# A gated linear attention layer, a retention layer and a final norm

A Trainium2 kernel in Tile, and a series of changes to it. Each change is traced through the code, then its result is given.

The kernel runs 256 tokens of width 2048 through a gated linear attention layer and a retention layer, then applies a final norm. Weights stream from HBM in sub-blocks of two 128-row tiles. ScalarE and VectorE split each sub-block into `hi` and `lo` halves, and TensorE adds three products per tile into PSUM tiles, mostly of the tags `acc0` to `acc3`; some column pairs are merged into a scheme with fewer products. `_plan` fixes the order of the sub-blocks, and `next_weights` hands them out by position, splitting `LOOK` ahead. Side work such as norms and transposes sits in generators that the matmul loops advance, and the framework derives semaphores and slot releases from the tracked accesses.

## The inputs

The reference program's inputs, by name, type and shape:

~~~text
x: float32 [1, 256, 2048]
positions: int32 [1, 256]
gla_norm: float32 [1, 2048]
gla_w_in: float32 [1, 2048, 10240]
gla_w_a1: float32 [1, 2048, 16]
gla_w_a2: float32 [1, 16, 1024]
gla_b_a: float32 [1, 1024]
gla_head_g: float32 [1, 4096]
gla_w_out: float32 [1, 4096, 2048]
ret_norm: float32 [1, 2048]
ret_w_in: float32 [1, 2048, 12288]
ret_gn_g: float32 [1, 4096]
ret_gn_b: float32 [1, 4096]
ret_w_out: float32 [1, 4096, 2048]
final_norm: float32 [2048]
~~~

## The kernel

This version passes the check below. Parts that the changes do not touch are left out, as marked.

~~~python
from collections import deque
from contextlib import ExitStack
import numpy as np
import concourse.bass as bass
import concourse.tile as tile
from concourse import mybir
from concourse._compat import with_exitstack
F32 = mybir.dt.float32
F32R = mybir.dt.float32r
BF16 = mybir.dt.bfloat16
I32 = mybir.dt.int32
AF = mybir.ActivationFunctionType
ALU = mybir.AluOpType
P = 128
SEQ = 256
D = 2048
EPS = 1e-6
NKT = D // P
GW = 512
SUB = 2
NSUB = NKT // SUB
QK = 4
LOOK = 3
DMA_LOOK = 6
NRAW = 8
GLA_H, RET_H, HK = 4, 8, 256
LEVELS = [1, 2, 4, 8, 16, 32, 64]
SCALE = 1.0 / 16.0
TWO_PI = 2.0 * np.pi
# ... lines 30 to 39 left out
MAGIC = 1.5 * 2.0**23
PI_F32 = float(np.nextafter(np.float32(np.pi), np.float32(0)))
S_GN, S_HG, S_RN, S_BA, S_IF = 0, 16, 48, 64, 72
S_N = 73
S_HEAD = 16
WARM = 10
SPARE = {"lc": ("ao", "rqk", "rv", "rg", "ro"), "qk": ("ao", "ro")}
def _spare(load):
    return [NRAW + n for n, kinds in enumerate(SPARE.values()) if load[0][0] in kinds]
def _plan():
    loads, subs = [], []
    def load(gid, j):
        loads.append((gid, j))
        return len(loads) - 1
    def use(c, pre=None, post=()):
        subs.append((c, pre, post))
    def plain(gid, js=range(NSUB)):
        for j in js:
            use(load(gid, j))
    def pair(g, v, q=None, order=None):
        order = (order or UNIT).split()
        x = [load(g, 0), load(g, 1)] if order[0] == "P1" else []
        z = []
        later = max(("P3", "P6"), key=order.index)
        for n, tok in enumerate(order):
            kind, i = tok[0], tok[1:]
            if kind in "qvg":
                plain({"q": q, "v": v, "g": g}[kind], [int(i)])
            elif tok == "z":
                z += [load(v, 2), load(v, 3)]
            elif tok == "P2":
                plain(g, [2, 3])
            else:
                if tok == "P1" and not x:
                    x += [load(g, 0), load(g, 1)]
                for j in range(2):
                    post = []
                    if tok == later:
                        post.append((z[j], (v, j)))
                    if tok == "P1":
                        post.append((x[j], (v, j)))
                    if tok == "P6":
                        post.append((x[j], (g, 2 + j)))
                    use(z[j] if tok in ("P3", "P7") else x[j], z[j] if tok == "P6" else None, post)
    def out_cols_of(name, half, cut, joint):
        for c in (0, 2):
            cols = [(name, half, c + n) for n in range(2)]
            if joint[c // 2]:
                pair(cols[1], cols[0])
                continue
            late = [range(NSUB)] if c or not cut else [range(cut), range(cut, NSUB)]
            for js in late:
                for x in cols:
                    plain(x, js)
    for half in range(2):
        for h in (2 * half, 2 * half + 1):
            plain(("aqk", h))
            for g in (2 * h, 2 * h + 1):
                if g in JOINT["a"]:
                    pair(("ag", g), ("av", g))
                else:
                    plain(("av", g))
                    plain(("ag", g))
        out_cols_of("ao", half, 0, JOINT["ao", half])
    for half in range(2):
        for h in range(4 * half, 4 * half + 4):
            pair(("rg", h), ("rv", h), ("rqk", h), ret_order(h))
        if half == 0:
            out_cols_of("ro", half, CUT, JOINT["ro", half])
    col = [("ro", 1, c) for c in range(4)]
    plain(col[0], range(CUT))
    plain(col[3], range(HEAD))
    plain(col[0], range(CUT, NSUB))
    pair(col[2], col[1])
    plain(col[3], range(HEAD, NSUB))
    places = {k: n for n, k in enumerate(loads)}
    for _, _, post in subs:
        for _, k in post:
            places.setdefault(k, len(places))
    last = {}
    for i, (c, pre, post) in enumerate(subs):
        last[c] = i
# ... lines 122 to 125 left out
    for c in range(len(loads)):
        b = min([*range(NRAW), *_spare(loads[c])], key=lambda n: free[n])
        buf.append(b)
        free[b] = last[c]
    return loads, subs, places, last, buf
UNIT = "P1 v4 z P3 v5 P5 v6 P6 P2 v7 P7 g4 g5 P8 g6 g7"
MIXED = "q0 q1 P1 q2 q3 q4 z P5 q5 P6 q6 q7 P2 P3 v4 v5 v6 P7 v7 g4 g5 P8 g6 g7"
WHOLE = " ".join(f"q{j}" for j in range(NSUB)) + " " + UNIT
def ret_order(h):
    return MIXED if h % 4 else WHOLE
CUT = 6
HEAD = 4
EARLY = 2
JOINT = {
    "a": (5, 7),
    ("ao", 0): (True, True),
    ("ao", 1): (False, True),
    ("ro", 0): (False, True),
    ("ro", 1): (False, False),
}
@with_exitstack
# ... lines 147 to 164 left out
):
    nc = tc.nc
    pool = lambda name, bufs, **kw: ctx.enter_context(tc.tile_pool(name=name, bufs=bufs, **kw))
# ... lines 168 to 186 left out
    def const(shape, name, dtype=F32):
        return one.tile(shape, dtype, tag=name, name=name)
    loads, subs, places, last_use, bufs = _plan()
    raws, splits = {}, {}
    emitted = {"raw": 0, "sub": 0}
    held = {}
    added = set()
    slots = deque(range(4))
    cur = {}
    last0 = len(subs) - (NSUB - HEAD)
    def acc(n, name, shape=(P, GW), which=None):
        out = []
        for i in range(n):
            k = slots[0] if which is None else which[i]
            if which is None:
                slots.rotate(-1)
            out.append(acc_p.tile(list(shape), F32, tag=f"acc{k}", name=f"{name}{i}"))
        return out
    def block(key):
        return w_all[places[key]].rearrange("p (k n) -> p k n", n=GW)
    def emit_raw(parts=1):
        c = emitted["raw"]
        if bufs[c] < NRAW:
            t = raw_p.tile([P, SUB, GW], F32, tag=f"raw{bufs[c]}", name=f"raw{c}")
        else:
            t = t4_p.tile([P, SUB, GW], F32, tag=list(SPARE)[bufs[c] - NRAW], name=f"raw{c}", bufs=1)
# ... lines 213 to 217 left out
        def load(k, n=1):
            sl = slice(k * step, (k + n) * step)
            nc.sync.dma_start(t[:, sl, :], src[:, sl, :])
# ... lines 221 to 231 left out
    def split_tiles(i):
        if i < last0:
            hi = hi_p.tile([P, SUB, GW], F32R, tag="hi", name=f"hi{i}")
            lo = lo_p.tile([P, SUB, GW], F32R, tag="lo", name=f"lo{i}")
            return hi, lo
        j = i - last0
        hi = xhl[:, j * SUB : (j + 1) * SUB].rearrange("p k a t -> p k (a t)")
        return hi, t4_p.tile([P, SUB, GW], F32R, tag="t4", name=f"tail{j}")
    def emit_split(pieces=1, between=None):
        i = emitted["sub"]
        c, pre, post = subs[i]
        emit_raws(c)
        src = raws[c]
        for n in range(i + 1, min(i + 1 + EARLY, len(subs))):
            at, by = subs[n][:2]
            if by is not None and n not in added:
                added.add(n)
                nc.vector.tensor_tensor(raws[at], raws[at], raws[by], ALU.add)
        hi, lo = split_tiles(i)
        step = SUB // pieces
        for k in range(pieces):
            sl = slice(k * step, (k + 1) * step)
            a = nc.scalar.activation(hi[:, sl], src[:, sl], AF.Copy)
            b = nc.vector.tensor_tensor(lo[:, sl], src[:, sl], hi[:, sl].bitcast(F32), ALU.subtract)
            if i >= last0 - 4:
                keep(a)
                keep(b)
            if i == 0:
                first(a, b)
                if k == 0:
                    between()
        splits[i] = (hi, lo)
        emitted["sub"] += 1
        for n, key in post:
            nc.gpsimd.dma_start(raws[n], block(key), accum_op=ALU.add)
        emit_raws(c)
    state = {"sub": 0}
    side = deque()
    def advance(n=1):
        for _ in range(n):
            while side:
                try:
                    next(side[0])
                    break
                except StopIteration:
                    side.popleft()
    def drain_side():
        while side:
            advance()
    def next_weights():
        i = state["sub"]
        while emitted["sub"] <= min(i + LOOK, len(subs) - 1):
            emit_split(2 if emitted["sub"] == 1 else 1)
        state["sub"] += 1
        return splits.pop(i)
    def mm3(ps, lhs, kt, t, hi, lo, q, begin=0, end=NKT):
        xh = lhs[:, kt, 0, t * P : (t + 1) * P]
        xl = lhs[:, kt, 1, t * P : (t + 1) * P]
        pin = keep if begin else lambda x: x
        pin(mm(ps, xh, hi[:, q, :], start=kt == begin, stop=False))
        pin(mm(ps, xh, lo[:, q, :], start=False, stop=False))
        pin(mm(ps, xl, hi[:, q, :], start=False, stop=kt == end - 1))
    def group_x(lhs, name, hook=None, deadline=None):
        ps = acc(2, f"{name}_ps")
        steps_x(ps, lhs, range(NSUB), hook, deadline)
        return ps
    def steps_x(ps, lhs, js, hook=None, deadline=None, end=NSUB):
        for j in js:
            if j == deadline:
                drain_side()
            hi, lo = next_weights()
            for q in range(SUB):
                for t in range(2):
                    mm3(ps[t], lhs, j * SUB + q, t, hi, lo, q, end=end * SUB)
            if hook is not None:
                hook(j)
            advance()
    def step_w(rhs, ps, j, given=True, early=False):
        hi, lo = next_weights()
        last = j == NSUB - 1
        order = [(q, c) for q in range(SUB) for c in range(4)]
# ... lines 313 to 341 left out
    def evac_w(ps, dst, name):
        tmp = t4_p.tile([P, 4, SEQ], F32, tag="t4", name=f"{name}_h2")
# ... lines 344 to 350 left out
    def three(ps, xh, xl, hi, lo, q, stop):
        start, again = id(ps) not in begun, {"skip_group_check": id(ps) in closed}
        begun.add(id(ps))
        pin = keep if cur.get("pin") else lambda x: x
        pin(mm(ps, xh, hi[:, q, :], start=start, stop=False, **again))
        pin(mm(ps, xh, lo[:, q, :], start=False, stop=False, **again))
        pin(mm(ps, xl, hi[:, q, :], start=False, stop=stop, **again))
        if stop:
            closed.add(id(ps))
    def product(ps, left, stop=False):
        for j in range(2):
            hi, lo = next_weights()
            for q in range(SUB):
                k = j * SUB + q
                three(ps, left(k, 0), left(k, 1), hi, lo, q, stop and k == QK - 1)
    def direct(lhs, ps, j, stop=False):
        hi, lo = next_weights()
        for t in range(2):
            cols = slice(t * P, (t + 1) * P)
            for q in range(SUB):
                kt = j * SUB + q
                three(ps[t], lhs[:, kt, 0, cols], lhs[:, kt, 1, cols], hi, lo, q, stop and q == SUB - 1)
    def sums_in_rs(name):
        s = rs_p.tile([P, 4, QK, 2, P], F32R, tag="rs", name=name)
        cur["s_whole"] = s
        return lambda n: s[:, 2 * n : 2 * n + 2]
    def sums_in_v(name):
        return lambda n: v_p.tile([P, 2, QK, 2, P], F32R, tag="v", name=f"{name}{n}")
    def make_sums(lhs, name, where):
        s = cur["s"] = [None] * 4
        room = where(name)
        tt = nc.vector.tensor_tensor
        y = [t4_p.tile([P, QK, SEQ], F32, tag="t4", name=f"{name}_y{i}") for i in range(2)]
        for i in range(2):
            part = lhs[:, i * QK : (i + 1) * QK].bitcast(F32)
            tt(y[i], part[:, :, 0, :], part[:, :, 1, :], ALU.add)
        yield
        one_, two = slice(0, P), slice(P, SEQ)
        f = [t4_p.tile([P, 2, QK, P], F32, tag="t4", name=f"{name}_f{i}") for i in range(2)]
        f3, f5, f6, f7 = f[0][:, 0], f[0][:, 1], f[1][:, 0], f[1][:, 1]
        tt(f5, y[0][:, :, two], y[1][:, :, two], ALU.subtract)
        tt(f6, f5, y[0][:, :, one_], ALU.subtract)
        yield
        tt(f3, f6, y[1][:, :, one_], ALU.add)
        tt(f7, y[0][:, :, one_], y[0][:, :, two], ALU.subtract)
        yield
        for i, x in ((0, f3), (1, f5), (2, f6), (3, f7)):
            if i % 2 == 0:
                two_ = room(i // 2)
                s[i], s[i + 1] = two_[:, 0], two_[:, 1]
            keep(nc.scalar.activation(s[i][:, :, 0, :], x, AF.Copy))
            keep(tt(s[i][:, :, 1, :], x, s[i][:, :, 0, :].bitcast(F32), ALU.subtract))
            if i % 2:
                yield
    def keep_sums(name):
        kept = dram_p.tile([P, 4 * QK * 2 * P], F32R, tag=name, name=f"{name}_kept")
        keep(nc.gpsimd.dma_start(kept, cur["s_whole"].rearrange("p i k a t -> p (i k a t)")))
        cur["kept"] = kept
    def reload_sums(name):
        room = sums_in_rs(name)
        cur["s"] = [room(i // 2)[:, i % 2] for i in range(4)]
        s = cur["s_whole"]
        nc.gpsimd.dma_start(s.rearrange("p i k a t -> p (i k a t)"), cur["kept"])
    def get_resid(name):
        r = rs_p.tile([P, 2, D], F32, tag="rs", name=name)
        nc.gpsimd.dma_start(r, cur["resid_at"])
        cur["resid"] = r
    def put_resid(name):
        at = dram_p.tile([P, 2, D], F32, tag=name, name=name)
        nc.scalar.dma_start(at, cur["resid"])
        cur["resid_at"] = at
    def rsqrt(y, m, n, name):
        s = st_p.tile([P, 4, n], F32, tag="nw", name=f"{name}_nw")
        a, b = s[:, 0, :], s[:, 1, :]
        nc.vector.tensor_scalar(a.bitcast(I32), m.bitcast(I32), 1, None, ALU.logical_shift_right)
        nc.vector.tensor_scalar(b.bitcast(I32), a.bitcast(I32), -1, 0x5F3759DF, ALU.mult, ALU.add)
        for it in range(3):
            nc.vector.scalar_tensor_tensor(a, b, -0.5, m, ALU.mult, ALU.mult)
            nc.vector.tensor_tensor(a, a, b, ALU.mult)
            nc.vector.scalar_tensor_tensor(y if it == 2 else b, a, 1.5, b, ALU.add, ALU.mult)
    def split_scaled(dst, src, scale):
        nc.scalar.activation(dst[:, 0], src, AF.Copy, scale=scale)
        nc.vector.scalar_tensor_tensor(
            dst[:, 1], src, scale, dst[:, 0].bitcast(F32), ALU.mult, ALU.subtract
        )
    sm = const([P, 96], "smalls")[:, 0:S_N]
    ident = const([P, P], "ident")
    cur["resid"] = rs_p.tile([P, 2, D], F32, tag="rs", name="resid")
    xhl = const([P, NKT, 2, SEQ], "xhl", F32R)
    ogt = const([P, NKT, 2, SEQ], "ogt", F32R)
    trig = const([P, 2, SEQ], "trig")
    rr = const([P, 2, 2], "rr")
# ... lines 443 to 445 left out
    mask_t = gn_p.tile([P, 8, P], BF16, tag="gn", name="mask")
    pat = const([P, 512], "pat", BF16)
    warm = sg_p.tile([P, 2, GW], F32, tag="sg", name="warm")[:, 0, 0:P]
    nc.gpsimd.memset(warm, 0.0)
    warm_ps = mis_p.tile([P, GW], F32, tag="mis", name="warm_ps")
# ... lines 451 to 458 left out
    def load_xt(c):
        t = t4_p.tile([P, 4, SEQ], F32, tag="t4", name=f"xt{c}")
        xts[c] = t
        def load(lo, hi, eng=nc.sync):
            eng.dma_start(t[:, lo:hi, :], x_t[:, c * 4 + lo : c * 4 + hi, :])
        return load
    def first(*ins):
        for x in ins:
            tc.stamp_issue_order_token(x.ins, "first")
    def make_xhl(kt):
        src, g = xts[kt // 4][:, kt % 4, :], head[:, kt : kt + 1]
        if kt > 0:
            a = nc.scalar.activation(xhl[:, kt, 0], src, AF.Copy, scale=g)
        else:
            a = nc.vector.tensor_scalar(xhl[:, kt, 0], src, g, None, ALU.mult)
        b = nc.vector.scalar_tensor_tensor(
            xhl[:, kt, 1], src, g, xhl[:, kt, 0].bitcast(F32), ALU.mult, ALU.subtract
        )
        if kt < 8:
            first(a, b)
    head = v_p.tile([P, 4 * GW], F32, tag="v", name="head")[:, 0 : S_HEAD + 4 * SEQ]
    xts[0] = head[:, S_HEAD : S_HEAD + 4 * SEQ].rearrange("p (k t) -> p k t", t=SEQ)
    def load_head(eng, lo, hi):
        at = slice(lo and S_HEAD + lo * SEQ, S_HEAD + hi * SEQ)
        eng.dma_start(head[:, at], x_head[:, at])
# ... lines 484 to 493 left out
    wa1_src = t4_p.tile([P, NKT, 16], F32, tag="qk", name="wa1_src", bufs=1)
# ... lines 495 to 499 left out
    wa1 = t4_p.tile([P, NKT, 48], F32R, tag="lc", name="wa1", bufs=1)
# ... lines 501 to 508 left out
    def token_norm(r, name, ts=slice(0, 2)):
        n = ts.stop - ts.start
        m = st_p.tile([P, n], F32, tag="m", name=f"{name}_m")
        ss = st_p.tile([P, n], F32, tag="ss", name=f"{name}_ss")
        nc.vector.tensor_reduce(ss, ssum[:, ts, :], mybir.AxisListType.X, ALU.add)
        nc.vector.tensor_scalar(m, ss, 1.0 / D, EPS, ALU.mult, ALU.add)
        rsqrt(r[:, 0, ts], m, n, name)
    def square_sum(t, c):
        junk = sg_p.tile([P, GW], F32, tag="sg", name="sqj")
        return nc.scalar.activation(
            junk, cur["resid"][:, t, c * GW : (c + 1) * GW], AF.Square, accum_out=ssum[:, t, c : c + 1]
        )
    zs = sc_p.tile([80, SEQ], F32R, tag="dm", name="zs", bufs=1)
    nc.gpsimd.memset(zs.bitcast(F32), 0.0)
    zps = mis_p.tile([48, 2, SEQ], F32, tag="mis", name="zps")
    def first_group(j):
# ... lines 525 to 538 left out
        if j == 6:
            keep(nc.sync.dma_start(ident, ident_in))
            wr = t4_p.tile([80, 2, GW], F32, tag="t4", name="wa2_src")
# ... lines 542 to 546 left out
            for hh in range(2):
                t = gn_p.tile([80, GW], F32R, tag="gn", name=f"wa2_{hh}")
# ... lines 549 to 554 left out
        for kt in kts if j else ():
            mm(zps, wa1[:, kt, :], xhl[:, kt, :, :], start=kt == 0, stop=kt == NKT - 1)
        if 0 < j < NSUB - 1:
            for kt in (2 * j + 2, 2 * j + 3):
                make_xhl(kt)
    def gate_low_rank():
        for t in range(2):
            keep(nc.sync.dma_start(cur["resid"][:, t, :], x_n[:, t, :]))
            yield
        nc.gpsimd.dma_start(mask_t, mask_in)
        for c in range(8):
            square_sum(c // 4, c % 4)
            if c % 2:
                yield
        token_norm(rr, "n1")
        nc.vector.tensor_tensor(rr[:, 1, :], rr[:, 0, :], rr[:, 0, :], ALU.mult)
        za = t4_p.tile([16, 4, SEQ], F32, tag="t4", name="za")
        nc.scalar.activation(za[:, 0, :], zps[0:16, 1, :], AF.Copy)
        nc.scalar.activation(za[:, 1, :], zps[32:48, 0, :], AF.Copy)
        nc.vector.tensor_tensor(za[:, 2, :], zps[0:16, 0, :], za[:, 0, :], ALU.add)
        nc.vector.tensor_tensor(za[:, 2, :], za[:, 2, :], za[:, 1, :], ALU.add)
        dg = t4_p.tile([P, 2, P], F32, tag="t4", name="dg")
        for t in range(2):
            nc.vector.tensor_scalar(dg[:, t, :], ident, rr[:, 0, t : t + 1], None, ALU.mult)
        yield
        rb = mis_p.tile([16, SEQ], F32, tag="mis", name="rb")
        for t in range(2):
            mm(rb[:, t * P : (t + 1) * P], ones, dg[:, t, :], start=True, stop=True)
        zt = za[:, 3, :]
        nc.vector.tensor_tensor(zt, rb, za[:, 2, :], ALU.mult)
        nc.vector.tensor_copy(zs[0:16], zt)
        nc.vector.tensor_tensor(zs[32:48], zt, zs[0:16].bitcast(F32), ALU.subtract)
        nc.vector.tensor_copy(zs[64:80], zt)
        yield
    def v_evac(ps, r2, name):
        v = v_p.tile([P, 2, 2, GW], F32R, tag="v", name=name)
        for t in range(2):
            nc.scalar.activation(v[:, t, 0, :], ps[t], AF.Copy, scale=r2[:, t : t + 1])
            nc.vector.scalar_tensor_tensor(
                v[:, t, 1, :], ps[t], r2[:, t : t + 1], v[:, t, 0, :].bitcast(F32), ALU.mult, ALU.subtract
            )
        return v
    def g_evac(ps, r, name):
        sg = sg_p.tile([P, 2, GW], F32, tag="sg", name=name)
        for t in range(2):
            keep(nc.scalar.activation(sg[:, t, :], ps[t], AF.Silu, scale=r[:, t : t + 1]))
        return sg
# ... lines 602 to 611 left out
    def transpose_out(src, kt0, scale0, dst, name):
        for half in range(2):
            tp = mis_p.tile([P, 2, SEQ], F32, tag="mis", name=f"{name}_tp{half}")
# ... lines 615 to 631 left out
    def split_scores(sc32, sc):
        nc.scalar.activation(sc[:, 0, :], sc32, AF.Copy)
        nc.vector.tensor_tensor(sc[:, 1, :], sc32, sc[:, 0, :].bitcast(F32), ALU.subtract)
    def gla_decay(h, box):
        lc = t4_p.tile([P, 2, 512], F32, tag="lc", name=f"lc{h}", bufs=1)
        tot = st_p.tile([P, 4, 2], F32, tag="tot", name=f"tot{h}")
        yp = mis_p.tile([P, 2, SEQ], F32, tag="mis", name=f"y{h}")
# ... lines 639 to 642 left out
        t = t4_p.tile([P, 2, 512], F32, tag="t4", name=f"ya{h}")
# ... lines 644 to 659 left out
    def gla_scores(h, box):
# ... lines 661 to 663 left out
        ps = [lev_p.tile([P, 4, P], F32, tag="lev", name=f"lv{h}_{t}") for t in range(2)]
        diag = mis_p.tile([P, 2, P], F32, tag="mis", name=f"dg{h}")
        s32 = sc_p.tile([P, 3, P], F32, tag="s32", name=f"s32_{h}", bufs=1)
# ... lines 667 to 671 left out
        qkp = t4_p.tile([P, 2, 512], F32R, tag="t4", name=f"qkp{h}")
        qk32 = t4_p.tile([P, 512], F32, tag="t4", name=f"qk32_{h}")
# ... lines 674 to 676 left out
        def diag_mm():
            for kt in range(2):
                for part in range(2):
                    src = qkp[:, part].rearrange("p (z k t) -> p z k t", z=2, k=2)[:, :, kt, :]
                    mm(diag, ones_r, src, start=kt + part == 0, stop=kt + part == 2)
        def at(a, start, *dims):
            return bass.AP(a.tensor, a.offset + start, [a.ap[0], *[list(d) for d in dims]])
        todo = [diag_mm]
        for li, B in enumerate(LEVELS):
            n = P // B
            w = t4_p.tile([P, 2, 512], F32, tag="t4", name=f"w{h}_{li}")
# ... lines 688 to 694 left out
            else:
                end = st_p.tile([P, 2, 1], F32, tag="ref", name=f"ref{h}")
# ... lines 697 to 709 left out
        w = t4_p.tile([P, 2, 512], F32, tag="t4", name=f"w{h}_x")
# ... lines 711 to 720 left out
        sc = sc_p.tile([P, 2, 384], F32R, tag="sc", name=f"sc{h}")
        m = t4_p.tile([P, 8, P], F32, tag="t4", name=f"m{h}")
# ... lines 723 to 737 left out
    def gla_head(h):
# ... lines 739 to 742 left out
        if h > 0:
            banks = acc(2, f"gqk{h}_ps", (P, 2, SEQ))
            banks += [lev_p.tile([P, 2, SEQ], F32, tag="lev", name=f"gqk{h}_ps{c}") for c in (2, 3)]
        ps = group_w(xhl, f"gqk{h}", None if h else first_group, banks)
        drain_side()
        def scores():
            yield from gla_scores(h, hw)
        qk = t4_p.tile([P, 2, 2 * SEQ], F32, tag="qk", name=f"qk{h}", bufs=1)
# ... lines 751 to 762 left out
        sso = st_p.tile([P, 2, 2], F32, tag="sso", name=f"sso{h}")
        def o_part(gi):
            g = 2 * h + gi
            if gi == 0:
                drain_side()
            po = [mis_p.tile([P, GW], F32, tag="mis", name=f"go{g}_ps{t}") for t in range(2)]
            o_mms(hw["sc"], vs[gi], po)
            o = o_p.tile([P, 2, GW], F32, tag="o", name=f"go{g}")
            with tc.high_priority():
                for t in range(2):
                    nc.scalar.activation(o[:, t, :], po[t], AF.Copy, scale=r[:, t : t + 1])
                    nc.scalar.activation(po[t], o[:, t, :], AF.Square, accum_out=sso[:, t, gi : gi + 1])
            os_.append(o)
            if gi == 1:
                side.append(og_part(0))
        def og_part(gj):
            g = 2 * h + gj
            if gj == 0:
                yield
                m = st_p.tile([P, 2], F32, tag="m", name=f"hm{h}")
                hr = st_p.tile([P, 2], F32, tag="hr", name=f"hr{h}")
# ... lines 784 to 796 left out
            yield from transpose_out(
                lambda t, j: o[:, t, j * P : (j + 1) * P],
                (g % 4) * 4,
                S_HG + 4 * g,
                ogt,
                f"got{g}",
            )
        def joint_turn(tok):
            if tok == "v4":
                o_part(0)
            elif tok == "g5":
                o_part(1)
            else:
                advance()
        for gi in range(2):
            g = 2 * h + gi
            if g in JOINT["a"]:
                v = v_p.tile([P, 2, 2, GW], F32R, tag="v", name=f"gv{g}")
                sg = sg_p.tile([P, 2, GW], F32, tag="sg", name=f"gsg{g}")
                o = o_p.tile([P, 2, GW], F32, tag="o", name=f"ge{g}")
# ... lines 817 to 824 left out
            def v_hook(j):
                if h > 0 and gi == 1 and j == 1:
                    o_part(0)
                if h == 1 and gi == 1 and j > 1:
                    if j == 2:
                        cur["making"] = make_sums(ogt, "osum", sums_in_v)
                    if j < 6:
                        next(cur["making"])
            def g_hook(j):
                if h == 0 and gi == 1 and j == 5:
                    o_part(0)
                if gi == 1 and j == (6 if h == 0 else 2):
                    o_part(1)
                if gi == 1 and h == 1 and j == 3:
                    next(cur["making"])
            if h == 0 and gi == 1:
                drain_side()
                side.append(scores())
            if h == 2 and gi == 0:
                side.append(make_sums(xhl, "xsum", sums_in_rs))
            pv = group_x(xhl, f"gv{g}", v_hook)
            vs.append(v_evac(pv, r2, f"gv{g}"))
            sgs.append(g_evac(group_x(xhl, f"gg{g}", g_hook), r, f"gsg{g}"))
        if 2 * h + 1 not in JOINT["a"]:
            drain_side()
        side.append(og_part(1))
    def out_cols(c, ps, t, first, final):
        dst = cur["resid"][:, t, c * GW : (c + 1) * GW]
        nc.vector.tensor_tensor(dst, ps, dst, ALU.add)
        if not first:
            square_sum(t, c)
        if final:
            nc.vector.tensor_tensor(dst, dst, fns[c], ALU.mult)
    fns = {}
    def out_transposes(c):
        return transpose_out(
            lambda t, j: cur["resid"][:, t, c * GW + j * P : c * GW + (j + 1) * P],
            4 * c,
            S_RN + 4 * c,
            xhl,
            f"xt2_{c}",
        )
    def out_pair(c, first, name, final=False):
        lhs, s = ogt, cur["s"]
        B, A, C, V1 = acc(4, f"{name}e{c}_ps", which=list(slots))
        slots.rotate(-2)
        onward = not (first or final)
        P5 = lev_p.tile([P, GW], F32, tag="lev", name=f"{name}e{c}_p5")
        plain = lambda kt0, t: lambda k, a: lhs[:, kt0 + k, a, t * P : (t + 1) * P]
        summed = lambda i: lambda k, a: s[i][:, k, a, :]
        u3 = t4_p.tile([P, 2, GW], F32, tag="t4", name=f"{name}e{c}_u3")[:, 0, :]
        def join(col, t, src, op=ALU.add):
            dst = cur["resid"][:, t, col * GW : (col + 1) * GW]
            if op == ALU.add:
                keep(nc.vector.tensor_tensor(dst, src, dst, ALU.add))
            else:
                keep(nc.vector.tensor_tensor(dst, dst, src, ALU.subtract))
        held_back = []
        def whole(col, t, now=False):
            if final and col == c and not now:
                held_back.append((col, t))
                return
            if not first:
                a = square_sum(t, col)
            if final:
                keep(a)
                dst = cur["resid"][:, t, col * GW : (col + 1) * GW]
                keep(nc.vector.tensor_tensor(dst, dst, fns[col], ALU.mult))
        late = deque([out_transposes(c)] if onward else [])
        def turn():
            advance()
            if late:
                next(late[0], None)
        g = c + 1
        cur["pin"] = final
        product(A, plain(0, 0), stop=True)
        advance()
        direct(lhs, (C, V1), 4)
        join(g, 0, A)
        advance()
        product(C, summed(0))
        advance()
        direct(lhs, (C, V1), 5)
        drain_side()
        product(P5, summed(1), stop=True)
        direct(lhs, (C, V1), 6)
        for t in range(2):
            join(c, t, P5)
        product(A, summed(2), stop=True)
        product(B, plain(4, 0))
        join(c, 0, A, ALU.subtract)
        direct(lhs, (C, V1), 7, stop=True)
        product(A, summed(3), stop=True)
        with tc.high_priority():
            keep(nc.scalar.activation(u3, A, AF.Copy))
        join(c, 0, C)
        whole(c, 0)
        direct(lhs, (B, A), 4)
# ... lines 923 to 926 left out
        turn()
        product(A, plain(4, 1))
        turn()
        direct(lhs, (B, A), 6)
        turn()
        while final and emitted["sub"] < len(subs):
            emit_split()
        for col, t in held_back:
            whole(col, t, True)
        direct(lhs, (B, A), 7, stop=True)
        join(g, 0, B)
        whole(g, 0)
        join(g, 1, A)
        whole(g, 1)
        if onward:
            for _ in late[0]:
                pass
            tasks.append(out_transposes(g))
        begun.clear()
        closed.clear()
    def norm_row(c):
        fns[c] = gn_p.tile([P, GW], F32, tag="gn", name=f"fn{c}")
        nc.gpsimd.dma_start(fns[c], final_norm[c * GW : (c + 1) * GW].partition_broadcast(P))
    def out_last(name):
        ps = acc(2, f"{name}0_ps")
        steps_x(ps, ogt, range(CUT), lambda j: step())
        part = acc(2, f"{name}3_ps")
        steps_x(part, ogt, range(HEAD), lambda j: step(), end=HEAD)
        get_resid(f"{name}_resid")
        for c in range(3):
            norm_row(c)
        steps_x(ps, ogt, range(CUT, NSUB), lambda j: step())
        while tasks:
            step()
        for t in range(2):
            dst = cur["resid"][:, t, 3 * GW : 4 * GW]
            nc.vector.tensor_tensor(dst, part[t], dst, ALU.add)
        for t in range(2):
            out_cols(0, ps[t], t, False, True)
        norm_row(3)
        slots.rotate(-1)
        out_pair(1, False, name, True)
    def out_half(first, final, name, cut=0, hook=None, joint=(False, False)):
        pend = {}
        for c in range(4):
            if joint[c // 2]:
                if c % 2 == 0:
                    out_pair(c, first, name)
                continue
            if cut and c == 0:
                if True:
                    for i in range(2):
                        pend[i] = acc(2, f"{name}{i}_ps")
                        steps_x(pend[i], ogt, range(cut), lambda j: hook(i, j))
                    get_resid(f"{name}_resid")
                    for i in range(2):
                        steps_x(pend[i], ogt, range(cut, NSUB), lambda j: hook(1, j))
            ps = pend[c] if c in pend else group_x(ogt, f"{name}{c}", deadline=None if c else 5)
            for t in range(2):
                out_cols(c, ps[t], t, first, final)
            if first or final:
                continue
            side.append(out_transposes(c))
            if joint[1] and c == 0:
                side.append(make_sums(ogt, "osum", sums_in_v))
    def rsqrt_col(y, sq, rest, name):
        s = st_p.tile([P, 4], F32, tag="nw", name=f"{name}_nw")
# ... lines 994 to 1000 left out
    def out_tail():
        kept = []
        half = GW // 2
        base = 3 * GW
        keep(nc.scalar.preload_act_table_set("natural_log_exp_and_others"))
        for t in range(2):
            pre = st_p.tile([P, 4], F32, tag="pre", name=f"pre{t}")
            nc.vector.tensor_reduce(pre[:, 0:1], ssum[:, t, 0:3], mybir.AxisListType.X, ALU.add)
            nc.vector.tensor_scalar(pre[:, 1:2], pre[:, 0:1], 1.0 / D, EPS, ALU.mult, ALU.add)
            ps = acc(2, f"tail_ps{t}", (P, half)) if t else acc(1, f"tail_ps{t}")
            for j in range(HEAD, NSUB):
                if t == 0:
                    kept.append(next_weights())
                hi, lo = kept[j - HEAD]
                if t == 0:
                    for q in range(SUB):
                        mm3(ps[0], ogt, j * SUB + q, t, hi, lo, q, HEAD * SUB)
                    continue
                cols = [slice(0, half), slice(half, GW)]
                order = [(q, n) for q in range(SUB) for n in range(2)]
                if j == NSUB - 1:
                    order = [(q, n) for n in range(2) for q in range(SUB)]
                for q, n in order:
                    mm3(ps[n], ogt, j * SUB + q, t, hi[:, :, cols[n]], lo[:, :, cols[n]], q, HEAD * SUB)
            sq = st_p.tile([P, 2], F32, tag="sq", name=f"sq{t}")
            last = o_p.tile([P, 2, GW], F32, tag="o", name=f"last{t}")[:, 0, :]
            for n in range(2):
                dst = cur["resid"][:, t, base + n * half : base + (n + 1) * half]
                nc.vector.tensor_tensor(dst, ps[n] if t else ps[0][:, n * half : (n + 1) * half], dst, ALU.add)
                junk = sg_p.tile([P, half], F32, tag="sg", name="sqj")
                nc.scalar.activation(junk, dst, AF.Square, accum_out=sq[:, n : n + 1])
                at = slice(n * half, (n + 1) * half)
                nc.vector.tensor_tensor(last[:, at], dst, fns[3][:, at], ALU.mult)
                if n == 0:
                    nc.vector.tensor_scalar(pre[:, 2:3], sq[:, 0:1], 1.0 / D, pre[:, 1:2], ALU.mult, ALU.add)
            rf = fin[:, 0, t : t + 1]
            rsqrt_col(rf, sq[:, 1:2], pre[:, 2:3], f"nf{t}")
            for piece, src, which in (
                (slice(2 * GW, 2 * GW + half), None, "v"),
                (slice(2 * GW + half, base), None, "s"),
                (slice(0, GW), None, "v"),
                (slice(GW, 2 * GW), None, "s"),
                (slice(base, 4 * GW), last, "v"),
            ):
                src = cur["resid"][:, t, piece] if src is None else src
                if which == "v":
                    nc.vector.tensor_scalar(src, src, rf, None, ALU.mult)
                else:
                    nc.scalar.activation(src, src, AF.Copy, scale=rf)
                eng = nc.scalar if which == "s" else nc.sync
                eng.dma_start(out[t * P : (t + 1) * P, piece], src)
    def rotary_tables():
        pi = t4_p.tile([P, 4, SEQ], F32, tag="t4", name="ang")
        ang, u1, u0 = pi[:, 1, :], pi[:, 2, :], pi[:, 3, :]
        ii = t4_p.tile([P, SEQ], I32, tag="t4", name="pos")
# ... lines 1056 to 1094 left out
    def ret_tasks(h, qk, r, r2, box):
        tt = lambda *x: keep(nc.vector.tensor_tensor(*x))
        a = t4_p.tile([P, 4, SEQ], F32, tag="t4", name=f"ra{h}")
        b = t4_p.tile([P, 4, SEQ], F32, tag="t4", name=f"rb{h}")
# ... lines 1099 to 1101 left out
        dm = sc_p.tile([P, 384], F32, tag="dm", name=f"dm{h}", bufs=1)
# ... lines 1103 to 1106 left out
        gg = gn_p.tile([P, GW], F32, tag="gn", name=f"gg{h}")
        gb = gn_p.tile([P, GW], F32, tag="gn", name=f"gb{h}")
# ... lines 1109 to 1114 left out
        qs = t4_p.tile([P, 2, 2, SEQ], F32R, tag="t4", name=f"rqs{h}")
        ks = t4_p.tile([P, 2, 2, P], F32R, tag="t4", name=f"rks{h}")
# ... lines 1117 to 1119 left out
        ps = mis_p.tile([P, 384], F32, tag="mis", name=f"rs{h}")
# ... lines 1121 to 1127 left out
        s32 = sc_p.tile([P, 384], F32, tag="s32", name=f"rs32_{h}", bufs=1)
        sc = sc_p.tile([P, 2, 384], F32R, tag="sc", name=f"rsc{h}")
# ... lines 1130 to 1133 left out
        po = [mis_p.tile([P, GW], F32, tag="mis", name=f"ro{h}_ps{t}") for t in range(2)]
        o_mms(sc, box["v"], po)
        o = o_p.tile([P, 2, GW], F32, tag="o", name=f"ro{h}")
        mv = st_p.tile([P, 2, 2], F32, tag="mv", name=f"mv{h}")
# ... lines 1138 to 1149 left out
        m = st_p.tile([P, 2], F32, tag="m", name=f"rm{h}")
        hr = st_p.tile([P, 2], F32, tag="hr", name=f"ra_{h}")
# ... lines 1152 to 1168 left out
    tasks = deque()
    def step(n=1):
        for _ in range(n):
            if tasks:
                try:
                    next(tasks[0])
                except StopIteration:
                    tasks.popleft()
    def ret_head(h):
# ... lines 1178 to 1181 left out
        q_ps += [lev_p.tile([P, 2, SEQ], F32, tag="lev", name=f"rqk{h}_ps{c}") for c in (2, 3)]
# ... lines 1183 to 1186 left out
        def qk_done():
# ... lines 1188 to 1190 left out
            qk = t4_p.tile([P, 4, SEQ], F32, tag="qk", name=f"rqk{h}", bufs=1)
            tmp = t4_p.tile([P, 4, SEQ], F32, tag="t4", name=f"rqk{h}_h2")
# ... lines 1193 to 1200 left out
        def tile_of(key, pool_, shape, dtype, name):
            def get():
                if key not in box:
                    box[key] = pool_.tile(shape, dtype, tag=key, name=name)
                return box[key]
# ... lines 1206 to 1212 left out
        def turn(tok):
            n = toks.index(tok)
            if n == drain:
                while tasks:
                    step()
                if mixed:
                    tasks.append(ret_tasks(h, box["qk"], r, r2, box))
            elif n < drain:
                if tok != "q7":
                    step()
            elif mixed:
                if tok not in ("P7", "g4", "g5"):
                    step()
            elif tok == "P8":
                tasks.append(ret_tasks(h, box["qk"], r, r2, box))
            elif tok in ("g6", "g7"):
                step()
        def banks(n):
            if n not in box:
                box[n] = acc(1, f"re{h}_ps{n}", which=[at[n]])[0]
            return box[n]
        values_and_gates(lhs, order, banks, v, sg, o, r, r2, turn, q_step)
    def values_and_gates(lhs, order, banks, v, sg, o, r, r2, turn, q_step=None):
        if not callable(banks):
            banks = banks.__getitem__
# ... lines 1238 to 1299 left out
        closed.clear()
    def out_steps(i, j):
        step()
    for h in range(2):
        gla_head(h)
    slots = deque((2, 3, 0, 1))
    out_half(True, False, "ga", joint=JOINT["ao", 0])
    slots = deque((2, 3, 0, 1))
    put_resid("resid_x")
    for h in range(2, 4):
        gla_head(h)
    get_resid("gb_resid")
    slots = deque((2, 3, 0, 1))
    out_half(False, False, "gb", joint=JOINT["ao", 1])
    put_resid("resid_g")
    if True:
        tasks.append(make_sums(xhl, "sums", sums_in_rs))
        for h in range(4):
            if h == 1:
# ... lines 1319 to 1324 left out
    if True:
        reload_sums("sums2")
        for h in range(4, 8):
            ret_head(h)
    slots = deque((2, 3, 0, 1))
    tasks.append(make_sums(ogt, "rsum2", sums_in_v))
    out_last("rb")
    slots = deque((1, 2, 3, 0))
    out_tail()
def _constants():
    s = np.arange(P)
    mask = np.zeros((P, 8, P), np.float32)
    for li, B in enumerate(LEVELS):
        mask[:, li, :] = np.where(s[:, None] // B == s[None, :] // B, SCALE, 0.0)
    mask[:, 7, :] = np.eye(P) * SCALE
    mask = mask.astype(mybir.dt.np(BF16))
    log_gamma = np.log1p(-np.exp2(-5.0 - np.arange(RET_H, dtype=np.float32))).astype(np.float64)
    dm = np.zeros((RET_H, P, 384), np.float32)
    time = (np.arange(P), SEQ - 1 - np.arange(P))
    for b, (zs, zt) in enumerate([(0, 0), (0, 1), (1, 1)]):
        d = time[zt][None, :] - time[zs][:, None]
        val = np.exp(log_gamma[:, None, None] * np.maximum(d, 0)) * SCALE
        dm[:, :, b * P : (b + 1) * P] = np.where(d >= 0, val, 0.0)
    inv_freq = (np.float64(10000.0) ** (-(np.arange(P) / P))).astype(np.float32)
    return mask, np.eye(P, dtype=np.float32), dm, inv_freq[:, None]
def _cols(v):
    return np.ascontiguousarray(v.reshape(-1, P).T)
def _slots(a):
    return np.ascontiguousarray(np.concatenate([a[:P], a[P:][::-1]], axis=0))
def _layout(i):
    gw, go = i["gla_w_in"][0], i["gla_w_out"][0]
    rw, ro = i["ret_w_in"][0], i["ret_w_out"][0]
    groups = {}
    def add(key, a):
        groups[key] = a.reshape(NSUB, SUB, P, GW).transpose(0, 2, 1, 3).reshape(NSUB, P, SUB * GW)
    for h in range(GLA_H):
# ... lines 1361 to 1408 left out
def kernel(**inputs):
# ... lines 1410 to 1414 left out
    for name, a in laid.items():
        arrays[f"in_{name}"] = a
        args.append(nc.dram_tensor(f"in_{name}", a.shape, mybir.dt.from_np(a.dtype), kind="ExternalInput").ap())
    args.append(nc.dram_tensor("out_0", (SEQ, D), F32, kind="ExternalOutput").ap())
# ... lines 1419 to 1423 left out
~~~

## The check

Each version is built for the chip and then run in the instruction-level simulator with its race detector on. The run must end, and the outputs must be finite and agree with the reference within bounds. A version can fail by a data race (a PSUM bank conflict among them), a semaphore race, a deadlock, NaN or inf, wrong values, a read of memory that it has not written, or a refusal by the build. The simulator fills memory that was never written with NaN and refuses most reads of bytes that still belong to an earlier tile. Tile gives a tile its slot at its first write; tiles of one tag take their slots in the order in which the code first writes them, while other ready work may be reordered; a deadlock over slots is found when the kernel is built.

## Change 1, to the kernel above

~~~diff
--- before.py
+++ after.py
@@ -193,7 +193,7 @@
     added = set()
     slots = deque(range(4))
     cur = {}
-    last0 = len(subs) - (NSUB - HEAD)
+    last0 = len(subs) - NSUB
     def acc(n, name, shape=(P, GW), which=None):
         out = []
         for i in range(n):
@@ -236,7 +236,12 @@
             return hi, lo
         j = i - last0
         hi = xhl[:, j * SUB : (j + 1) * SUB].rearrange("p k a t -> p k (a t)")
+        if j < 4:
+            if j % 2 == 0:
+                tails.append(v_p.tile([P, 2, SUB, GW], F32R, tag="v", name=f"tail{j}"))
+            return hi, tails[-1][:, j % 2]
         return hi, t4_p.tile([P, SUB, GW], F32R, tag="t4", name=f"tail{j}")
+    tails = []
     def emit_split(pieces=1, between=None):
         i = emitted["sub"]
         c, pre, post = subs[i]
@@ -302,7 +307,7 @@
             hi, lo = next_weights()
             for q in range(SUB):
                 for t in range(2):
-                    mm3(ps[t], lhs, j * SUB + q, t, hi, lo, q, end=end * SUB)
+                    mm3(ps[t], lhs, j * SUB + q, t, hi, lo, q)
             if hook is not None:
                 hook(j)
             advance()
@@ -351,10 +356,9 @@
     def three(ps, xh, xl, hi, lo, q, stop):
         start, again = id(ps) not in begun, {"skip_group_check": id(ps) in closed}
         begun.add(id(ps))
-        pin = keep if cur.get("pin") else lambda x: x
-        pin(mm(ps, xh, hi[:, q, :], start=start, stop=False, **again))
-        pin(mm(ps, xh, lo[:, q, :], start=False, stop=False, **again))
-        pin(mm(ps, xl, hi[:, q, :], start=False, stop=stop, **again))
+        mm(ps, xh, hi[:, q, :], start=start, stop=False, **again)
+        mm(ps, xh, lo[:, q, :], start=False, stop=False, **again)
+        mm(ps, xl, hi[:, q, :], start=False, stop=stop, **again)
         if stop:
             closed.add(id(ps))
     def product(ps, left, stop=False):
@@ -929,43 +933,17 @@
         turn()
         direct(lhs, (B, A), 6)
         turn()
-        while final and emitted["sub"] < len(subs):
-            emit_split()
-        for col, t in held_back:
-            whole(col, t, True)
         direct(lhs, (B, A), 7, stop=True)
         join(g, 0, B)
         whole(g, 0)
         join(g, 1, A)
         whole(g, 1)
-        if onward:
+        if not first:
             for _ in late[0]:
                 pass
             tasks.append(out_transposes(g))
         begun.clear()
         closed.clear()
-    def norm_row(c):
-        fns[c] = gn_p.tile([P, GW], F32, tag="gn", name=f"fn{c}")
-        nc.gpsimd.dma_start(fns[c], final_norm[c * GW : (c + 1) * GW].partition_broadcast(P))
-    def out_last(name):
-        ps = acc(2, f"{name}0_ps")
-        steps_x(ps, ogt, range(CUT), lambda j: step())
-        part = acc(2, f"{name}3_ps")
-        steps_x(part, ogt, range(HEAD), lambda j: step(), end=HEAD)
-        get_resid(f"{name}_resid")
-        for c in range(3):
-            norm_row(c)
-        steps_x(ps, ogt, range(CUT, NSUB), lambda j: step())
-        while tasks:
-            step()
-        for t in range(2):
-            dst = cur["resid"][:, t, 3 * GW : 4 * GW]
-            nc.vector.tensor_tensor(dst, part[t], dst, ALU.add)
-        for t in range(2):
-            out_cols(0, ps[t], t, False, True)
-        norm_row(3)
-        slots.rotate(-1)
-        out_pair(1, False, name, True)
     def out_half(first, final, name, cut=0, hook=None, joint=(False, False)):
         pend = {}
         for c in range(4):
@@ -973,6 +951,11 @@
                 if c % 2 == 0:
                     out_pair(c, first, name)
                 continue
+            if final:
+                fns[c] = gn_p.tile([P, GW], F32, tag="gn", name=f"fn{c}")
+                nc.gpsimd.dma_start(fns[c], final_norm[c * GW : (c + 1) * GW].partition_broadcast(P))
+                if c == 3:
+                    break
             if cut and c == 0:
                 if True:
                     for i in range(2):
@@ -1008,20 +991,20 @@
             nc.vector.tensor_reduce(pre[:, 0:1], ssum[:, t, 0:3], mybir.AxisListType.X, ALU.add)
             nc.vector.tensor_scalar(pre[:, 1:2], pre[:, 0:1], 1.0 / D, EPS, ALU.mult, ALU.add)
             ps = acc(2, f"tail_ps{t}", (P, half)) if t else acc(1, f"tail_ps{t}")
-            for j in range(HEAD, NSUB):
+            for j in range(NSUB):
                 if t == 0:
                     kept.append(next_weights())
-                hi, lo = kept[j - HEAD]
+                hi, lo = kept[j]
                 if t == 0:
                     for q in range(SUB):
-                        mm3(ps[0], ogt, j * SUB + q, t, hi, lo, q, HEAD * SUB)
+                        mm3(ps[0], ogt, j * SUB + q, t, hi, lo, q)
                     continue
                 cols = [slice(0, half), slice(half, GW)]
                 order = [(q, n) for q in range(SUB) for n in range(2)]
                 if j == NSUB - 1:
                     order = [(q, n) for n in range(2) for q in range(SUB)]
                 for q, n in order:
-                    mm3(ps[n], ogt, j * SUB + q, t, hi[:, :, cols[n]], lo[:, :, cols[n]], q, HEAD * SUB)
+                    mm3(ps[n], ogt, j * SUB + q, t, hi[:, :, cols[n]], lo[:, :, cols[n]], q)
             sq = st_p.tile([P, 2], F32, tag="sq", name=f"sq{t}")
             last = o_p.tile([P, 2, GW], F32, tag="o", name=f"last{t}")[:, 0, :]
             for n in range(2):
@@ -1327,9 +1310,7 @@
         for h in range(4, 8):
             ret_head(h)
     slots = deque((2, 3, 0, 1))
-    tasks.append(make_sums(ogt, "rsum2", sums_in_v))
-    out_last("rb")
-    slots = deque((1, 2, 3, 0))
+    out_half(False, True, "rb", CUT, out_steps)
     out_tail()
 def _constants():
     s = np.arange(P)
~~~

The change drops `out_last`, runs the last output half through `out_half` and all of column 3 through `out_tail`, and stores the last eight splits in `xhl`, `v_p` and `t4_p`. Two things are to be checked: whether `_plan` lists the `("ro", 1, c)` weights in the order `next_weights` hands them out, and whether each `xhl` slice that `split_tiles` overwrites has no remaining reader of its earlier contents.

`_plan` is untouched. For half 1 of `ro` it lists column 0 subs 0–5, column 3 subs 0–3 (`plain(col[3], range(HEAD))`), column 0 subs 6–7, 22 uses from `pair(col[2], col[1])` and column 3 subs 4–7, which makes 38. `next_weights` returns `splits.pop(i)` by position alone. `out_half` takes 6 for `pend[0]`, 6 for `pend[1]`, then 2 and 2, then 8 for column 2, and `out_tail` takes 8, which makes 32.

Only the first six match. `pend[1]`, column 1, receives column 3 subs 0–3 and column 0 subs 6–7. `pend[0]` ends on column 2 subs 0–1. Column 2 accumulates pair uses 4–11, which include column 1 blocks and merged `x` blocks.

The first tail split is emitted at `LOOK` before `last0`, 11 uses from the end and so inside this half. The half multiplies from `ogt`, and `if first or final:` skips its transposes, so the `xhl` slices have no earlier contents left to serve. The weight order alone puts foreign weights into all four output columns.

Verdict: it gives wrong values.

Result: the version gave wrong values.

~~~text
output 0 (1, 256, 2048): relative error 9.416e-01 (under 2e-2 is asked for); farthest at (0, 151, 1030): -4.421949863433838 for 9.379157066345215
~~~

## Change 2, to the kernel above

~~~diff
--- before.py
+++ after.py
@@ -281,7 +281,7 @@
     def next_weights():
         i = state["sub"]
         while emitted["sub"] <= min(i + LOOK, len(subs) - 1):
-            emit_split(2 if emitted["sub"] == 1 else 1)
+            emit_split()
         state["sub"] += 1
         return splits.pop(i)
     def mm3(ps, lhs, kt, t, hi, lo, q, begin=0, end=NKT):
@@ -515,7 +515,7 @@
         rsqrt(r[:, 0, ts], m, n, name)
     def square_sum(t, c):
         junk = sg_p.tile([P, GW], F32, tag="sg", name="sqj")
-        return nc.scalar.activation(
+        nc.scalar.activation(
             junk, cur["resid"][:, t, c * GW : (c + 1) * GW], AF.Square, accum_out=ssum[:, t, c : c + 1]
         )
     zs = sc_p.tile([80, SEQ], F32R, tag="dm", name="zs", bufs=1)
@@ -879,24 +879,15 @@
                 keep(nc.vector.tensor_tensor(dst, src, dst, ALU.add))
             else:
                 keep(nc.vector.tensor_tensor(dst, dst, src, ALU.subtract))
-        held_back = []
-        def whole(col, t, now=False):
-            if final and col == c and not now:
-                held_back.append((col, t))
-                return
+        def whole(col, t):
             if not first:
-                a = square_sum(t, col)
-            if final:
-                keep(a)
-                dst = cur["resid"][:, t, col * GW : (col + 1) * GW]
-                keep(nc.vector.tensor_tensor(dst, dst, fns[col], ALU.mult))
-        late = deque([out_transposes(c)] if onward else [])
+                square_sum(t, col)
+        late = deque() if first else deque([out_transposes(c)])
         def turn():
             advance()
             if late:
                 next(late[0], None)
         g = c + 1
-        cur["pin"] = final
         product(A, plain(0, 0), stop=True)
         advance()
         direct(lhs, (C, V1), 4)
@@ -931,8 +922,6 @@
         turn()
         while final and emitted["sub"] < len(subs):
             emit_split()
-        for col, t in held_back:
-            whole(col, t, True)
         direct(lhs, (B, A), 7, stop=True)
         join(g, 0, B)
         whole(g, 0)
@@ -964,7 +953,7 @@
         for t in range(2):
             out_cols(0, ps[t], t, False, True)
         norm_row(3)
-        slots.rotate(-1)
+        slots.rotate(1)
         out_pair(1, False, name, True)
     def out_half(first, final, name, cut=0, hook=None, joint=(False, False)):
         pend = {}
~~~

The change simplifies `whole` in `out_pair`, removes `held_back` and the final-pass pinning, sets `late` from `first` alone, and rotates `slots` the other way. Two things are to be checked: whether columns 1 and 2 of `cur["resid"]` are multiplied by `fns` before `out_tail` writes them out, and whether `out_transposes` in the final pair writes no part of `xhl` that holds tail `hi` splits.

Column 0 gets its factor in `out_cols(0, ps[t], t, False, True)`, and column 3 gets it where `out_tail` multiplies by `fns[3]` into `last`. Columns 1 and 2 belong to `out_pair(1, False, name, True)`, with `c` 1 and `g` 2. There the new `whole` holds only `square_sum(t, col)`; the deleted multiply by `fns[col]` was the one place that applied their factor. `out_tail` then scales those pieces by `rf` and stores them. `norm_row` loads `fns[1]` and `fns[2]`, and nothing reads them. Output columns 512 to 1535 leave without the final norm weight.

`late` now holds `out_transposes(1)`, aimed at `xhl` from block 4, where tail splits 2 and 3 (blocks 4–7) also go. Only `turn()` advances it here, since `onward` is false. After `direct(lhs, (B, A), 6)` and the last `turn()`, the `while final` loop emits exactly those two splits. The transposed writes are therefore issued first, and tracking orders the overlapping writes, so the splits survive. The missing factor alone makes the values wrong.

Verdict: it gives wrong values.

Result: the version gave wrong values.

~~~text
output 0 (1, 256, 2048): relative error 4.526e-01 (under 2e-2 is asked for); farthest at (0, 95, 1527): 4.399974822998047 for 12.563163757324219
~~~

## Change 3, to the kernel above

~~~diff
--- before.py
+++ after.py
@@ -281,7 +281,7 @@
     def next_weights():
         i = state["sub"]
         while emitted["sub"] <= min(i + LOOK, len(subs) - 1):
-            emit_split(2 if emitted["sub"] == 1 else 1)
+            emit_split()
         state["sub"] += 1
         return splits.pop(i)
     def mm3(ps, lhs, kt, t, hi, lo, q, begin=0, end=NKT):
@@ -515,7 +515,7 @@
         rsqrt(r[:, 0, ts], m, n, name)
     def square_sum(t, c):
         junk = sg_p.tile([P, GW], F32, tag="sg", name="sqj")
-        return nc.scalar.activation(
+        nc.scalar.activation(
             junk, cur["resid"][:, t, c * GW : (c + 1) * GW], AF.Square, accum_out=ssum[:, t, c : c + 1]
         )
     zs = sc_p.tile([80, SEQ], F32R, tag="dm", name="zs", bufs=1)
@@ -879,17 +879,12 @@
                 keep(nc.vector.tensor_tensor(dst, src, dst, ALU.add))
             else:
                 keep(nc.vector.tensor_tensor(dst, dst, src, ALU.subtract))
-        held_back = []
-        def whole(col, t, now=False):
-            if final and col == c and not now:
-                held_back.append((col, t))
-                return
+        def whole(col, t):
             if not first:
-                a = square_sum(t, col)
+                square_sum(t, col)
             if final:
-                keep(a)
                 dst = cur["resid"][:, t, col * GW : (col + 1) * GW]
-                keep(nc.vector.tensor_tensor(dst, dst, fns[col], ALU.mult))
+                nc.vector.tensor_tensor(dst, dst, fns[col], ALU.mult)
         late = deque([out_transposes(c)] if onward else [])
         def turn():
             advance()
@@ -931,8 +926,6 @@
         turn()
         while final and emitted["sub"] < len(subs):
             emit_split()
-        for col, t in held_back:
-            whole(col, t, True)
         direct(lhs, (B, A), 7, stop=True)
         join(g, 0, B)
         whole(g, 0)
@@ -964,7 +957,7 @@
         for t in range(2):
             out_cols(0, ps[t], t, False, True)
         norm_row(3)
-        slots.rotate(-1)
+        slots.rotate(1)
         out_pair(1, False, name, True)
     def out_half(first, final, name, cut=0, hook=None, joint=(False, False)):
         pend = {}
~~~

The change runs `whole` at once instead of through `held_back`, drops its `keep` calls, splits sub 1 in one piece, and rotates `slots` the other way. Two things are to be checked: whether each `acc` bank of the final `out_pair` is released before `out_tail` first writes its tag, and whether `square_sum` reads each completed column of `cur["resid"]` before the `fns` multiply overwrites it.

`out_last` takes `acc2` and `acc3` for `ps`, then `acc0` and `acc1` for `part`, which leaves `slots` at (2, 3, 0, 1). `slots.rotate(1)` gives (1, 2, 3, 0), so `B, A, C, V1` are `acc1`, `acc2`, `acc3`, `acc0`. The adds that read `part` and `ps` are issued before that. `out_tail` takes `acc1`, then `acc2` and `acc3`. Their last printed readers `join(g, 0, B)`, `join(g, 1, A)` and `join(c, 0, C)` come earlier in the code and wait for nothing in `out_tail`, so each bank is released.

For column `c`, `P5`, `A` and `C` are joined before `whole(c, 0)`; for `g`, each `whole` follows its last `join`. The calls keep their places, and where `first` and `final` are both false a pair already takes the square at once there. Inside `whole`, `square_sum` is issued before the multiply on the same bytes, so tracking makes VectorE wait for ScalarE's read, with or without `keep`. The sums use unscaled columns, and both columns still get `fns`. Splitting sub 1 in one piece writes the same `hi` and `lo` elements.

Verdict: it passes the check.

Result: the version passed the check.

## Change 4, to the kernel above

~~~diff
--- before.py
+++ after.py
@@ -85,7 +85,7 @@
         for c in (0, 2):
             cols = [(name, half, c + n) for n in range(2)]
             if joint[c // 2]:
-                pair(cols[1], cols[0])
+                pair(cols[1], cols[0], order=LATE if cols[0] == ("ao", 1, 0) else None)
                 continue
             late = [range(NSUB)] if c or not cut else [range(cut), range(cut, NSUB)]
             for js in late:
@@ -130,6 +130,7 @@
     return loads, subs, places, last, buf
 UNIT = "P1 v4 z P3 v5 P5 v6 P6 P2 v7 P7 g4 g5 P8 g6 g7"
 MIXED = "q0 q1 P1 q2 q3 q4 z P5 q5 P6 q6 q7 P2 P3 v4 v5 v6 P7 v7 g4 g5 P8 g6 g7"
+LATE = "P1 P2 z P3 v4 P5 v5 P6 v6 v7 P7 g4 g5 P8 g6 g7"
 WHOLE = " ".join(f"q{j}" for j in range(NSUB)) + " " + UNIT
 def ret_order(h):
     return MIXED if h % 4 else WHOLE
@@ -139,7 +140,7 @@
 JOINT = {
     "a": (5, 7),
     ("ao", 0): (True, True),
-    ("ao", 1): (False, True),
+    ("ao", 1): (True, True),
     ("ro", 0): (False, True),
     ("ro", 1): (False, False),
 }
@@ -288,9 +289,10 @@
         xh = lhs[:, kt, 0, t * P : (t + 1) * P]
         xl = lhs[:, kt, 1, t * P : (t + 1) * P]
         pin = keep if begin else lambda x: x
-        pin(mm(ps, xh, hi[:, q, :], start=kt == begin, stop=False))
-        pin(mm(ps, xh, lo[:, q, :], start=False, stop=False))
-        pin(mm(ps, xl, hi[:, q, :], start=False, stop=kt == end - 1))
+        onto = {"skip_group_check": True} if begin else {}
+        pin(mm(ps, xh, hi[:, q, :], start=kt == 0, stop=False, **onto))
+        pin(mm(ps, xh, lo[:, q, :], start=False, stop=False, **onto))
+        pin(mm(ps, xl, hi[:, q, :], start=False, stop=kt == end - 1, **onto))
     def group_x(lhs, name, hook=None, deadline=None):
         ps = acc(2, f"{name}_ps")
         steps_x(ps, lhs, range(NSUB), hook, deadline)
@@ -376,8 +378,8 @@
         return lambda n: s[:, 2 * n : 2 * n + 2]
     def sums_in_v(name):
         return lambda n: v_p.tile([P, 2, QK, 2, P], F32R, tag="v", name=f"{name}{n}")
-    def make_sums(lhs, name, where):
-        s = cur["s"] = [None] * 4
+    def make_sums(lhs, name, where, key="s"):
+        s = cur[key] = [None] * 4
         room = where(name)
         tt = nc.vector.tensor_tensor
         y = [t4_p.tile([P, QK, SEQ], F32, tag="t4", name=f"{name}_y{i}") for i in range(2)]
@@ -801,7 +803,10 @@
                 ogt,
                 f"got{g}",
             )
+        making = make_sums(ogt, "osum2", sums_in_v, "next_s") if h == 3 else None
         def joint_turn(tok):
+            if making and tok in ("P3", "P5", "P6", "v7", "g6"):
+                next(making)
             if tok == "v4":
                 o_part(0)
             elif tok == "g5":
@@ -864,7 +869,13 @@
             xhl,
             f"xt2_{c}",
         )
-    def out_pair(c, first, name, final=False):
+    def tail_banks(t):
+        w = GW // 2 if t else GW
+        ps = acc(2, f"tail_ps{t}", (P, w), which=[2, 3]) if t else acc(1, f"tail_ps{t}", which=[1])
+        for n, p in enumerate(ps):
+            keep(nc.scalar.activation(p, cur["resid"][:, t, 3 * GW + n * w : 3 * GW + (n + 1) * w], AF.Copy))
+        return ps
+    def out_pair(c, first, name, final=False, late_direct=False):
         lhs, s = ogt, cur["s"]
         B, A, C, V1 = acc(4, f"{name}e{c}_ps", which=list(slots))
         slots.rotate(-2)
@@ -898,22 +909,42 @@
         g = c + 1
         cur["pin"] = final
         product(A, plain(0, 0), stop=True)
-        advance()
-        direct(lhs, (C, V1), 4)
-        join(g, 0, A)
-        advance()
-        product(C, summed(0))
-        advance()
-        direct(lhs, (C, V1), 5)
-        drain_side()
-        product(P5, summed(1), stop=True)
-        direct(lhs, (C, V1), 6)
-        for t in range(2):
-            join(c, t, P5)
-        product(A, summed(2), stop=True)
-        product(B, plain(4, 0))
-        join(c, 0, A, ALU.subtract)
-        direct(lhs, (C, V1), 7, stop=True)
+        if late_direct:
+            product(B, plain(4, 0))
+            join(g, 0, A)
+            product(C, summed(0))
+            while len(side) > 1:
+                advance()
+            advance()
+            direct(lhs, (C, V1), 4)
+            advance()
+            product(P5, summed(1), stop=True)
+            advance()
+            direct(lhs, (C, V1), 5)
+            for t in range(2):
+                join(c, t, P5)
+            drain_side()
+            product(A, summed(2), stop=True)
+            direct(lhs, (C, V1), 6)
+            join(c, 0, A, ALU.subtract)
+            direct(lhs, (C, V1), 7, stop=True)
+        else:
+            advance()
+            direct(lhs, (C, V1), 4)
+            join(g, 0, A)
+            advance()
+            product(C, summed(0))
+            advance()
+            direct(lhs, (C, V1), 5)
+            drain_side()
+            product(P5, summed(1), stop=True)
+            direct(lhs, (C, V1), 6)
+            for t in range(2):
+                join(c, t, P5)
+            product(A, summed(2), stop=True)
+            product(B, plain(4, 0))
+            join(c, 0, A, ALU.subtract)
+            direct(lhs, (C, V1), 7, stop=True)
         product(A, summed(3), stop=True)
         with tc.high_priority():
             keep(nc.scalar.activation(u3, A, AF.Copy))
@@ -929,6 +960,8 @@
         turn()
         direct(lhs, (B, A), 6)
         turn()
+        if final:
+            cur["tail0"] = tail_banks(0)
         while final and emitted["sub"] < len(subs):
             emit_split()
         for col, t in held_back:
@@ -941,7 +974,7 @@
         if onward:
             for _ in late[0]:
                 pass
-            tasks.append(out_transposes(g))
+            (side if c == 0 else tasks).append(out_transposes(g))
         begun.clear()
         closed.clear()
     def norm_row(c):
@@ -971,7 +1004,7 @@
         for c in range(4):
             if joint[c // 2]:
                 if c % 2 == 0:
-                    out_pair(c, first, name)
+                    out_pair(c, first, name, late_direct=c == 0 and name == "gb")
                 continue
             if cut and c == 0:
                 if True:
@@ -1309,6 +1342,7 @@
     for h in range(2, 4):
         gla_head(h)
     get_resid("gb_resid")
+    cur["s"] = cur["next_s"]
     slots = deque((2, 3, 0, 1))
     out_half(False, False, "gb", joint=JOINT["ao", 1])
     put_resid("resid_g")
~~~

The change makes the first `("ao", 1)` pair joint in `LATE` order, and adds `tail_banks`, which copies residual into PSUM, while `mm3` starts only at block 0. Two things are to be checked: whether the `tail_ps` banks `out_tail` accumulates into hold defined contents counted exactly once, and whether `og_part` writes `ogt` blocks 8 to 15 before `direct` reads them under `late_direct`.

In the final pair `slots` is (3, 0, 1, 2), so `C` is `acc1`. `tail_banks(0)` then allocates a tile on `acc1` and ScalarE copies the residual of column 3 into it; only `cur["tail0"]` keeps it. `out_tail` still runs `ps = acc(1, f"tail_ps{t}")` with `slots` at (1, 2, 3, 0), which makes a second tile on `acc1`. Its loop covers `j` 4 to 7, so `kt` runs from 8 to 15, and `start=kt == 0` is never true.

The new tile's first access is therefore an accumulating matmul. It adds onto bytes that the tile never wrote and that belong to the copy's tile, and the simulator refuses that read. A chip would be harmed too: by the Trainium skill's PSUM page, bits set by `C`'s matmuls make it accumulate onto the copy, and `out_tail` then adds the residual again.

Under `late_direct`, `while len(side) > 1:` exhausts `og_part(0)`, blocks 8–11, before `direct` 4 and 5. The `advance()` calls that follow complete blocks 12–15 before `direct` 6 and 7. That place holds; the tail bank does not.

Verdict: it reads memory that it has not written, or goes out of bounds.

Result: the version read memory that it had not written, or went out of bounds.

~~~text
RuntimeError: Attempt to read data for psum tensor tail_ps00_11917 (id: 251) accessed memory that's potentially conflicting with
  - tail_ps00_11879 (line 204, id: 250)
~~~
